# A change to a kernel

A Trainium2 kernel in raw Bass for eight cores. Each change is traced through the code before it is run; then its result is given, and at the end why.

## The inputs

From the reference program:

~~~python
D_MODEL = 1024
BATCH = 8
SEQ = 2048
DEPTH = 1
DEC_BATCH = 128
DEC_SEQ = 4
PAST_LEN = 16384
PAGE_SIZE = 128
D_MIX = D_MODEL
D_POOL = D_MIX // 2
D_CONV = D_MIX - D_POOL
POOL_WINDOWS = (2, 4, 8, 16)
N_POOL_GROUPS = len(POOL_WINDOWS)
POOL_GC = D_POOL // N_POOL_GROUPS
POOL_BUF = max(POOL_WINDOWS) - 1
N_CONV_HEADS = 8
CONV_HEAD_DIM = D_CONV // N_CONV_HEADS
CONV_W = 3
D_FF = 2816
D_IN_PROJ = D_POOL + 3 * D_CONV
RMS_EPS = 1e-6
kernel_name = 'hybrid_pool_shortconv_convffn_step'
def setup_inputs(seed: int = 0) -> dict:
    key = jax.random.key(seed)
    ks = jax.random.split(key, 24)
    f32 = jnp.float32
    nrm = lambda k, s, sc: jax.random.normal(k, s, f32) * sc
    return {
        'x_prompt': nrm(ks[0], (BATCH, SEQ, D_MODEL), 1.0),
        'x_sample': nrm(ks[1], (DEC_BATCH, DEC_SEQ, D_MODEL), 1.0),
        'state_pool': nrm(ks[2], (DEPTH, DEC_BATCH, POOL_BUF, D_POOL), 1.0),
        'state_conv': nrm(ks[3], (DEPTH, DEC_BATCH, CONV_W - 1, D_CONV), 1.0),
        'state_ffn': nrm(ks[4], (DEPTH, DEC_BATCH, CONV_W - 1, 2 * D_FF), 1.0),
        'c_prompt': nrm(ks[5], (BATCH, D_MODEL), 1.0),
        'c_sample': nrm(ks[6], (DEC_BATCH, D_MODEL), 1.0),
        'w_ada': nrm(ks[7], (DEPTH, D_MODEL, 6 * D_MODEL), 0.02),
        'b_ada': nrm(ks[8], (DEPTH, 6 * D_MODEL), 0.02),
        'g_pre_mix': 1.0 + nrm(ks[9], (DEPTH, D_MODEL), 0.05),
        'g_post_mix': 1.0 + nrm(ks[10], (DEPTH, D_MODEL), 0.05),
        'g_pre_ffn': 1.0 + nrm(ks[11], (DEPTH, D_MODEL), 0.05),
        'g_post_ffn': 1.0 + nrm(ks[12], (DEPTH, D_MODEL), 0.05),
        'w_in': nrm(ks[13], (DEPTH, D_MODEL, D_IN_PROJ), D_MODEL ** -0.5),
        'pool_w': nrm(ks[14], (DEPTH, N_POOL_GROUPS, POOL_GC, POOL_GC), POOL_GC ** -0.5),
        'pool_scale': 1.0 + nrm(ks[15], (DEPTH, D_POOL), 0.1),
        'conv_w': nrm(ks[16], (DEPTH, CONV_W, D_CONV), CONV_W ** -0.5),
        'w_out': nrm(ks[17], (DEPTH, D_MIX, D_MODEL), D_MIX ** -0.5),
        'ffn_w_up': nrm(ks[18], (DEPTH, D_MODEL, 2 * D_FF), D_MODEL ** -0.5),
        'ffn_conv_w': nrm(ks[19], (DEPTH, CONV_W, 2 * D_FF), CONV_W ** -0.5),
        'ffn_w_down': nrm(ks[20], (DEPTH, D_FF, D_MODEL), D_FF ** -0.5),
    }
~~~

## The kernel

This version passes the check below. Parts that the changes do not touch are left out, as marked.

~~~python
import numpy as np
from contextlib import ExitStack
import concourse.bass as bass
import concourse.mybir as mybir
from concourse.bass_utils import run_bass_kernel_spmd
F32 = mybir.dt.float32
BF16 = mybir.dt.bfloat16
AF = mybir.ActivationFunctionType
ALU = mybir.AluOpType
NCORES = 8
D = 1024
KC = 8
T = 2048
NS = 16
DS = 4
TS = NS * DS
# ... lines 17 to 21 left out
WIN = (2, 4, 8, 16)
PB = 15
NV = 196
V_GPRE = 0
V_GFFN = 8
V_BADA = 16
V_PSC = 48
# ... lines 29 to 34 left out
class Region:
# ... lines 36 to 40 left out
    def alias(self, olds):
        for o in olds:
            if o.w is not None:
                self.r.append(o.w)
            self.r.extend(o.r)
# ... lines 46 to 50 left out
class Op:
    __slots__ = ("eng", "fn", "deps", "order", "sig", "need", "dma", "sem", "n", "idx", "cost", "nbytes", "start", "fin")
# ... lines 53 to 59 left out
        self.eng = eng
# ... lines 61 to 67 left out
    def activation(self, out=None, in_=None, func=None, bias=None, scale=None, accum_out=None):
        self.us += 0.2 + 0.0008 * _free(in_) + (0.2 if accum_out is not None else 0.0) + (0.1 if scale is not None else 0.0)
# ... lines 70 to 79 left out
    def tensor_scalar(self, out, a, s1, s2, op0, op1=None):
        self._vec(out, 0.17, 0.0006)
# ... lines 82 to 93 left out
class Sched:
# ... lines 95 to 102 left out
        o.eng = eng
# ... lines 104 to 136 left out
    def op(self, eng, fn, reads=(), writes=(), deps=()):
        return self._mk(eng, fn, reads, writes, deps)
    def dma(self, eng, fn, sem, n, reads=(), writes=(), deps=()):
# ... lines 140 to 221 left out
    def emit(self, eng, e):
        waited = {}
        for o in self.ops[eng]:
# ... lines 225 to 229 left out
            for s, v in need.items():
                if waited.get(s, 0) < v:
# ... lines 232 to 247 left out
def mm_group(out_ap, lhs_list, rhs_list):
    def fn(e):
        n = len(lhs_list)
        inst = None
        for i in range(n):
            inst = e.matmul(out_ap, lhs_list[i], rhs_list[i], start=(i == 0), stop=(i == n - 1))
        return inst
    return fn
def mm_part(out_ap, lhs_list, rhs_list, first, last):
    def fn(e):
        n = len(lhs_list)
        inst = None
        for i in range(n):
            inst = e.matmul(out_ap, lhs_list[i], rhs_list[i], start=(first and i == 0), stop=(last and i == n - 1))
        return inst
    return fn
def tr_group(outs, ins, ident):
    def fn(e):
        inst = None
        for o, i in zip(outs, ins):
            inst = e.transpose(o, i, ident)
        return inst
    return fn
def build_program():
# ... lines 272 to 286 left out
    pw_d = din("pool_w", [128, 512])
# ... lines 288 to 300 left out
    arena = es.enter_context(nc.sbuf_tensor("arena", [128, ARENA_BYTES // 2], BF16))
    cur = [0]
    place = {}
    def alloc(shape, dtype):
        esz = 4 if dtype == F32 else 2
        n = 1
        for s in shape[1:]:
            n *= s
        off = cur[0]
        cur[0] += (n * esz + 31) // 32 * 32
        assert cur[0] <= ARENA_BYTES, ("SBUF arena overflow", cur[0])
        ap = arena[:, off // 2: off // 2 + n * esz // 2]
        if dtype == F32:
            ap = ap.bitcast(F32)
        if len(shape) == 3:
            ap = ap.rearrange("p (a b) -> p a b", b=shape[2])
        elif len(shape) == 4:
            ap = ap.rearrange("p (a b c) -> p a b c", b=shape[2], c=shape[3])
        if shape[0] < 128:
            ap = ap[0:shape[0]]
        place[id(ap)] = (off, off + n * esz)
        return ap
    def overlap(lo, hi, olds):
        return [r for ap, regs in olds if place[id(ap)][0] < hi and lo < place[id(ap)][1] for r in regs]
    VECS = alloc([128, NV], F32)
    VD = alloc([128, 16], F32)
    CTS = alloc([128, KC, 18], F32)
    SC = alloc([128, KC, 18], BF16)
    G18 = alloc([18, D], F32)
    G1T = alloc([128, KC, 17], F32)
    S1T = alloc([128, KC, 17], F32)
# ... lines 332 to 335 left out
    INVC = alloc([128, 4, 16], F32)
# ... lines 337 to 353 left out
    H2A = alloc([128, KC, 1024], BF16)
    end = cur[0]
    cur[0] = h2a_off
    ROWB1 = alloc([128, D], F32)
    ROWG1 = alloc([128, D], F32)
    assert cur[0] <= end
    cur[0] = end
    win_off = cur[0]
    WINP = alloc([128, KC, 512], BF16)
# ... lines 363 to 369 stand in the diff
    TT_ = [alloc([128, VW], F32) for _ in range(2)]
    SBW = NS * (PB + DS)
    TP = [alloc([128, SBW], F32) for _ in range(2)]
    QB = [alloc([128, 514], F32) for _ in range(4)]
    XC = alloc([128, 512], F32)
    ACC = alloc([128, 512], F32)
    VS = alloc([128, 4, NS, PB + DS], F32)
    QS = alloc([128, 4, NS, 2 + DS], F32)
    XCS = alloc([128, TS], F32)
    ACCS = alloc([128, TS], F32)
    XN1 = [alloc([128, D], BF16) for _ in range(4)]
    x_end = max(cur[0], x_off + 4 * 4096 + NPAIR * 2 * (1024 + TS))
# ... lines 382 to 386 left out
    PADA = [alloc([128, KC, 256], BF16) for _ in range(8)]
    assert cur[0] <= y_end
    cur[0] = y_end
    BYS = alloc([128, KC, TS], BF16)
    GT1P = alloc([128, D], F32)
    GT1S = alloc([128, D], F32)
    XN2 = [alloc([128, D], BF16) for _ in range(4)]
    p1_end = cur[0]
    XNS = QB[0].bitcast(BF16)[:, 0:D]
    G2COLS = 1024 + TS
# ... lines 397 to 401 left out
    TSB = [alloc([128, 4, TS], F32) for _ in range(2)]
# ... lines 403 to 421 left out
    PS = es.enter_context(nc.psum_tensor("ps", [128, 8, 512], F32))
    def psb(b):
        return PS[:, b, :].bitcast(BF16)
# ... lines 425 to 427 left out
    K = Sched()
    R = Region
    r_ps = [R("ps%d" % i) for i in range(8)]
# ... lines 431 to 436 left out
    r_tmp = R("tmp")
    r_vecs, r_vd, r_sc, r_idb, r_invc, r_eps = [R(n) for n in
                                                             ("vecs", "vd", "sc", "idb", "invc", "eps")]
    r_g1, r_s1, r_g2, r_s2 = R("g1"), R("s1"), R("g2"), R("s2")
    r_gt1, r_gt = R("gt1"), R("gt")
# ... lines 442 to 450 left out
    def release_xt(i):
        assert i not in xt_free
        xt_free.append(i)
# ... lines 454 to 477 left out
    def dma1(eng, out_ap, in_ap, reads=(), writes=(), sem=None, deps=()):
        return K.dma(eng, lambda e: [e.dma_start(out=out_ap, in_=in_ap)], sem if sem is not None else next_misc(), 1,
                     reads=reads, writes=writes, deps=deps)
    def flat(ap):
        return ap.rearrange("p k n -> p (k n)")
    def ring_load(src):
        i = ring_i[0] % RING_N
        ring_i[0] += 1
        dma1("pool", flat(RING[i]), src, writes=[r_ring[i]], sem=s_ring[i])
        return i
    def tile_rows(t):
        return (t * 128, 128) if t < 16 else (T, TS)
    ST_SS1, ST_RS1, ST_SSM, ST_RSM, ST_SS2, ST_RS2, ST_SSF, ST_RSF = range(8)
    r_stat = [[R("stat%d_%d" % (k, t)) for t in range(17)] for k in range(8)]
    def rms_act(src_ap, rows, k_ss, k_rs, t, src_regs, junk, r_junk):
        K.op("act", lambda e: e.activation(out=junk, in_=src_ap, func=AF.Square, accum_out=STAT[0:rows, k_ss, t:t + 1]),
             reads=src_regs, writes=[r_stat[k_ss][t], r_junk])
        K.op("act", lambda e: e.activation(out=STAT[0:rows, k_rs, t:t + 1], in_=STAT[0:rows, k_ss, t:t + 1],
                                           func=AF.Sqrt, bias=EPSB[0:rows, :], scale=1.0 / D),
# ... lines 497 to 500 left out
    def load_x(t, src_d, reads=(), deps=(), eng="sp"):
        r0, rows = tile_rows(t)
        xi = next_xt()
        dma1(eng, XT[xi][0:rows, :], src_d[r0:r0 + rows, :], reads=reads, writes=[r_xt[xi]], sem=s_xt[xi] if eng == "sp" else None, deps=deps)
        return xi
    dma1("sp", CTS, cT_d.rearrange("(kc p) s -> p kc s", p=128), writes=[r_sc])
    dma1("sp", IDF, ident_d, writes=[r_tmp])
    dma1("sp", VECS, vecs_d, writes=[r_vecs])
    r_poolw = R("poolw")
    r_win = [R("win%d" % i) for i in range(5)]
    r_wout = [R("wout%d" % i) for i in range(2)]
    r_xn1 = [R("xn1_%d" % i) for i in range(4)]
    r_xn2 = [R("xn2_%d" % i) for i in range(4)]
    r_xns = R("xns")
    xload = {}
    def h_load(t, eng="sp"):
        xload[t] = load_x(t, x_d, eng=eng)
    def h_buf(t):
        return (XN2[0], r_xn2[0]) if t == 16 else (XN1[t % 4], r_xn1[t % 4])
    def h_act(t):
        r0, rows = tile_rows(t)
        xi = xload[t]
        xn, r_xn = h_buf(t)
        rms_act(XT[xi][0:rows, :], rows, ST_SS1, ST_RS1, t, [r_xt[xi]], xn[0:rows, :], r_xn)
    def h_dve(t):
        r0, rows = tile_rows(t)
        xi = xload.pop(t)
        xn, r_xn = h_buf(t)
        rms_recip(rows, ST_RS1, t)
        K.op("dve", lambda e: e.tensor_scalar(xn[0:rows, :], XT[xi][0:rows, :], STAT[0:rows, ST_RS1, t:t + 1], None, ALU.mult),
             reads=[r_xt[xi], r_stat[ST_RS1][t]], writes=[r_xn])
        release_xt(xi)
    for t in range(4):
        h_load(t)
    ada = {}
    r_pada = [R("pada%d" % i) for i in range(8)]
    def ada_src(vec, p):
        k = vec * 4 + p
        if vec < 2:
            return wada1_d[k * 128:(k + 1) * 128, :]
        return wada2_d[(k - 8) * 256:(k - 7) * 256, :].rearrange("(a q) n -> q a n", q=128)
    def ada_load(vec, p, deps=()):
        i = ada_i[0] % 2
# ... lines 544 to 560 stand in the diff
        for g, w in enumerate(WIN):
            for t in range(w - 1):
                inst = e.memset(INVC[:, g, t:t + 1], 1.0 / (t + 1))
            inst = e.memset(INVC[:, g, w - 1:16], 1.0 / w)
        return inst
    K.op("dve", _invc, writes=[r_invc])
    K.op("act", lambda e: e.activation(out=SC, in_=CTS, func=AF.Silu), reads=[r_sc], writes=[r_sc])
    K.op("dve", lambda e: e.tensor_copy(IDB, IDF), reads=[r_tmp], writes=[r_idb])
    def _vd(e):
        e.tensor_scalar(VD[:, 0:8], VECS[:, V_BADA + 8:V_BADA + 16], 1.0, None, ALU.add)
# ... lines 571 to 582 stand in the diff
    r_tp = [R("tp%d" % i) for i in range(2)]
    r_xc, r_acc, r_xcs, r_accs = R("xc"), R("acc"), R("xcs"), R("accs")
    r_vs = [R("vs%d" % i) for i in range(4)]
    r_qs = [R("qs%d" % i) for i in range(4)]
    r_rows1, r_rows2 = R("rows1"), R("rows2")
    r_hb = [[R("hb%d_%d" % (i, k)) for k in range(4)] for i in range(2)]
    r_hs = R("hs")
    r_by = [[R("by%d_%d" % (c, k)) for k in range(KC)] for c in range(4)]
    r_bys = [R("bys%d" % k) for k in range(KC)]
    def _z(e):
        inst = None
        for g in range(4):
            inst = e.memset(VB[g][:, 0:16], 0.0)
        for j in range(4):
            inst = e.memset(QB[j][:, 0:2], 0.0)
        for i in range(2):
            inst = e.memset(TP[i], 0.0)
        return inst
    K.op("pool", _z, writes=r_vb + r_qb + r_tp)
# ... lines 602 to 617 stand in the diff
        outs, ins = [], []
        for kk in range(2):
            for tt in range(4):
                outs.append(psb(bank)[:, kk * 512 + tt * 128:kk * 512 + (tt + 1) * 128])
                ins.append(xns[tt][:, (2 * gi + kk) * 128:(2 * gi + kk + 1) * 128])
        K.op("pe", tr_group(outs, ins, IDB), reads=r_xns_ + [r_idb], writes=[r_ps[bank]])
    def h_ev(gi, bank, eng, GT, ST, r_mod, dst, c0, r_dst):
        def f(e):
            inst = None
            for kk in range(2):
                kc = 2 * gi + kk
                o_, i_ = dst[:, kc, c0:c0 + 512], psb(bank)[:, kk * 512:(kk + 1) * 512]
                if eng == "act":
                    inst = e.activation(out=o_, in_=i_, func=AF.Identity, bias=ST[:, kc, 0:1], scale=GT[:, kc, 0:1])
                else:
                    inst = e.tensor_scalar(o_, i_, GT[:, kc, 0:1], ST[:, kc, 0:1], ALU.mult, ALU.add)
            return inst
        K.op(eng, f, reads=[r_ps[bank]] + r_mod, writes=[r_dst])
    def samp_tr_ev(bank, xn, r_xn, GT, ST, r_mod, dst, c0, r_dst):
        K.op("pe", tr_group([psb(bank)[:, kc * 128:kc * 128 + TS] for kc in range(KC)],
                            [xn[0:TS, kc * 128:(kc + 1) * 128] for kc in range(KC)], IDB[0:TS, 0:TS]),
             reads=[r_xn, r_idb], writes=[r_ps[bank]])
        src = psb(bank).rearrange("p (k n) -> p k n", k=KC)[:, :, 0:TS].rearrange("p k (s r) -> p k s r", r=DS)
        o_ = dst[:, :, c0:c0 + TS].rearrange("p k (s r) -> p k s r", r=DS)
        chain(K, "dve", [lambda e: e.tensor_tensor(o_, src, GT[:, :, 1:17].unsqueeze(3).to_broadcast([128, KC, NS, DS]), ALU.mult),
                         lambda e: e.tensor_tensor(o_, o_, ST[:, :, 1:17].unsqueeze(3).to_broadcast([128, KC, NS, DS]), ALU.add)],
              [r_ps[bank]] + r_mod, [r_dst])
    def h_T(c, gi, bank, eng):
        h_tr(gi, bank, XN1, r_xn1)
        h_ev(gi, bank, eng, G1T, S1T, [r_g1, r_s1], HB[c % 2], 0, r_hb[c % 2][gi])
    def ada_piece(vec, p, bank, dst, r_dst, bcol, gcol):
        wt, r_wt = ada.pop((vec, p))
        def f(e):
            inst = None
            for q in range(2):
                for kc in range(KC):
                    inst = e.matmul(PS[:, bank, q * 18:(q + 1) * 18], wt[:, kc, q * 128:(q + 1) * 128], SC[:, kc, :],
                                    start=(kc == 0), stop=(kc == KC - 1))
            return inst
        op = K.op("pe", f, reads=[r_wt, r_sc], writes=[r_ps[bank]])
        src = PS[:, bank, 0:36].rearrange("p (q s) -> p q s", q=2)[:, :, 0:17]
        d = dst[:, 2 * p:2 * p + 2, :]
        b = (VD if gcol is not None else VECS)[:, bcol + 2 * p:bcol + 2 * p + 2].unsqueeze(2).to_broadcast([128, 2, 17])
        fns = [lambda e: e.tensor_tensor(d, src, b, ALU.add)]
        if gcol is not None:
            g_ = VECS[:, gcol + 2 * p:gcol + 2 * p + 2].unsqueeze(2).to_broadcast([128, 2, 17])
            fns.append(lambda e: e.tensor_tensor(d, d, g_, ALU.mult))
        chain(K, "dve", fns, [r_ps[bank], r_vd, r_vecs], [r_dst])
        return op
    def gate_piece(vec, p, bank, rowb, rowg, r_rows, dstP, dstS, r_dst):
        wt, r_wt = ada.pop((vec, p))
        sl = slice(p * 256, (p + 1) * 256)
        K.op("pe", mm_group(PS[0:18, bank, 0:256], [SC[:, kc, :] for kc in range(KC)], [wt[:, kc, :] for kc in range(KC)]),
             reads=[r_wt, r_sc], writes=[r_ps[bank]])
        chain(K, "dve", [lambda e: e.tensor_tensor(G18[:, sl], PS[0:18, bank, 0:256], rowb[0:18, sl], ALU.add),
                         lambda e: e.tensor_tensor(G18[:, sl], G18[:, sl], rowg[0:18, sl], ALU.mult)],
              [r_ps[bank], r_rows], [r_g18])
        if p == 3:
            scr = dout("scr%d" % vec, [18, D])
            r_scr = R("scr%d" % vec)
            out_ops.append(dma1("sp", scr, G18, reads=[r_g18], writes=[r_scr]))
# ... lines 679 to 696 stand in the diff
    def mm_seq(jobs):
        def f(e):
            inst = None
            for (o_, l_, r_, st, sp_) in jobs:
# ... lines 701 to 708 stand in the diff
                 writes=[r_wout[hb]])
# ... lines 710 to 732 stand in the diff
        scur = 0
        for lev in range(g + 1, 0, -1):
            sh = 1 << (lev - 1)
            bounds.append((sh, max(cur_lo, sh)))
            cur_lo = max(cur_lo - sh, 0)
        bounds.reverse()
        srcb, rsrc = V, rV
        for n_, (sh, lo_) in enumerate(bounds):
            dstb, rdst = TT_[n_ % 2], r_tt[n_ % 2]
            K.op("dve", lambda e, dstb=dstb, srcb=srcb, lo_=lo_, sh=sh: e.tensor_tensor(
                dstb[:, lo_:528], srcb[:, lo_:528], srcb[:, lo_ - sh:528 - sh], ALU.add), reads=[rsrc], writes=[rdst])
            srcb, rsrc = dstb, rdst
        Sw, rSw = srcb, rsrc
        Dt, rD = BY[c % 3][:, g, :], r_by[c][g]
        fns = [lambda e: e.scalar_tensor_tensor(Dt, Sw[:, 16:528], 1.0 / w, V[:, 16:528], ALU.mult, ALU.subtract)]
        if c == 0:
# ... lines 749 to 757 stand in the diff
            vf = VS[:, g, :, :].rearrange("p s r -> p (s r)")
            ps3 = PS[:, sbank, 0:TS]
            K.op("act", lambda e: e.activation(out=v3[:, :, PB:PB + DS], in_=ps3.rearrange("p (s r) -> p s r", r=DS),
                                               func=AF.Copy), reads=[r_ps[sbank]], writes=[r_vs[g]])
            srcb, rsrc = vf, r_vs[g]
            for n_ in range(g + 1):
                sh = 1 << n_
                lo_ = sh
                dstb, rdst = TP[n_ % 2], r_tp[n_ % 2]
                K.op("dve", lambda e, dstb=dstb, srcb=srcb, lo_=lo_, sh=sh: e.tensor_tensor(
                    dstb[:, lo_:SBW], srcb[:, lo_:SBW], srcb[:, lo_ - sh:SBW - sh], ALU.add), reads=[rsrc], writes=[rdst])
                srcb, rsrc = dstb, rdst
            s3 = srcb.rearrange("p (s r) -> p s r", r=PB + DS)
            K.op("dve", lambda e: e.scalar_tensor_tensor(BYS[:, g, :].rearrange("p (s r) -> p s r", r=DS), s3[:, :, PB:PB + DS],
                                                         1.0 / w, v3[:, :, PB:PB + DS], ALU.mult, ALU.subtract),
                 reads=[rsrc, r_vs[g]], writes=[r_bys[g]])
        return op
    r_wfold = [R("wfold%d" % g) for g in range(4)]
    def wfold(g):
        b = 0 if g % 2 == 0 else 6
        for hb in range(2):
            op = K.op("pe", mm_group(PS[:, b + hb, :], [POOLW[:, g, :]], [WOUT[:, g, hb * 512:(hb + 1) * 512]]),
                      reads=[r_poolw, r_wout[0]], writes=[r_ps[b + hb]])
        K.op("act", lambda e: e.activation(out=WOUT[:, g, :], in_=PS[:, b:b + 2, :].rearrange("p a n -> p (a n)"), func=AF.Copy),
             reads=[r_ps[b], r_ps[b + 1]], writes=[r_wfold[g]])
    def V_item(c, j, samp):
        bx, bc, bb = 2, 3, 4
        sbank = misc_bank() if samp else None
        for n_, bk in enumerate((bx, bc, bb)):
            K.op("pe", mm_seq(proj(c, bk, WINJ[j], 128 * n_, sbank, 64 * n_)),
                 reads=[r_win[1 + j]] + r_hb[c % 2] + ([r_hs] if samp else []),
                 writes=[r_ps[bk]] + ([r_ps[sbank]] if samp else []))
        w0 = VECS[:, V_CW + 0 * 4 + j:V_CW + 0 * 4 + j + 1]
        w1 = VECS[:, V_CW + 1 * 4 + j:V_CW + 1 * 4 + j + 1]
        w2 = VECS[:, V_CW + 2 * 4 + j:V_CW + 2 * 4 + j + 1]
        Q, rQ = QB[j], r_qb[j]
        K.op("act", lambda e: e.activation(out=XC, in_=PS[:, bx, :], func=AF.Copy), reads=[r_ps[bx]], writes=[r_xc])
        K.op("dve", lambda e: e.tensor_tensor(Q[:, 2:514], PS[:, bc, :], XC, ALU.mult), reads=[r_ps[bc], r_xc], writes=[rQ])
        K.op("act", lambda e: e.activation(out=ACC, in_=Q[:, 2:514], func=AF.Copy, scale=w2), reads=[rQ, r_vecs], writes=[r_acc])
        K.op("dve", lambda e: e.scalar_tensor_tensor(ACC, Q[:, 1:513], w1, ACC, ALU.mult, ALU.add), reads=[rQ, r_vecs], writes=[r_acc])
        K.op("dve", lambda e: e.scalar_tensor_tensor(ACC, Q[:, 0:512], w0, ACC, ALU.mult, ALU.add), reads=[rQ, r_vecs], writes=[r_acc])
        K.op("dve", lambda e: e.tensor_tensor(BY[c % 3][:, 4 + j, :], ACC, PS[:, bb, :], ALU.mult),
             reads=[r_acc, r_ps[bb]], writes=[r_by[c][4 + j]])
        if c < 3:
            K.op("act", lambda e: e.activation(out=Q[:, 0:2], in_=Q[:, 512:514], func=AF.Copy), reads=[], writes=[rQ])
        else:
            K.op("pool", lambda e: e.tensor_copy(NPC[:, j, PB:PB + 2], Q[:, 512:514]), reads=[rQ], writes=[r_npc[4 + j]])
        if samp:
            sb = PS[:, sbank, 0:3 * TS]
            q3 = QS[:, j, :, :]
            a3 = ACCS.rearrange("p (s r) -> p s r", r=DS)
            K.op("act", lambda e: e.activation(out=XCS, in_=sb[:, 0:TS], func=AF.Copy), reads=[r_ps[sbank]], writes=[r_xcs])
            K.op("dve", lambda e: e.tensor_tensor(q3[:, :, 2:6], sb[:, TS:2 * TS].rearrange("p (s r) -> p s r", r=DS),
                                                  XCS.rearrange("p (s r) -> p s r", r=DS), ALU.mult),
                 reads=[r_ps[sbank], r_xcs], writes=[r_qs[j]])
            K.op("act", lambda e: e.activation(out=a3, in_=q3[:, :, 2:2 + DS], func=AF.Copy, scale=w2),
                 reads=[r_qs[j], r_vecs], writes=[r_accs])
            chain(K, "dve", [
                lambda e: e.scalar_tensor_tensor(a3, q3[:, :, 1:1 + DS], w1, a3, ALU.mult, ALU.add),
                lambda e: e.scalar_tensor_tensor(a3, q3[:, :, 0:DS], w0, a3, ALU.mult, ALU.add)], [r_qs[j], r_vecs], [r_accs])
            K.op("dve", lambda e: e.tensor_tensor(BYS[:, 4 + j, :], ACCS, sb[:, 2 * TS:3 * TS], ALU.mult),
                 reads=[r_accs, r_ps[sbank]], writes=[r_bys[4 + j]])
# ... lines 820 to 823 left out
    def post_b1(t, b, xi, k_ss, k_rs, GTt, r_gtt, final):
        r0, rows = tile_rows(t)
        psv = PS[0:rows, b:b + 2, :].rearrange("p a n -> p (a n)")
        rms_act(psv, rows, k_ss, k_rs, t, [r_ps[b], r_ps[b + 1]], TMP[0:rows, :], r_tmp)
        rms_recip(rows, k_rs, t)
        K.op("dve", lambda e: e.scalar_tensor_tensor(TMP[0:rows, :], psv, STAT[0:rows, k_rs, t:t + 1], GTt[0:rows, :],
                                                     ALU.mult, ALU.mult),
             reads=[r_ps[b], r_ps[b + 1], r_stat[k_rs][t], r_gtt], writes=[r_tmp])
        K.op("dve",
             lambda e: e.tensor_tensor(XT[xi][0:rows, :], TMP[0:rows, :], XT[xi][0:rows, :], ALU.add),
             reads=[r_tmp], writes=[r_xt[xi]])
        return dma1("sp", y_d[r0:r0 + rows, :], XT[xi][0:rows, :], reads=[r_xt[xi]], writes=[r_yd[t]], sem=s_o_xt[xi])
    def O_mm(t, b):
        r0, rows = tile_rows(t)
        if t == 16:
            lhs = [BYS[:, kc, :] for kc in range(KC)]
            rr = r_bys
        else:
            lhs = [BY[(t // 4) % 3][:, kc, (t % 4) * 128:(t % 4 + 1) * 128] for kc in range(KC)]
            rr = r_by[t // 4]
        for hb in range(2):
            K.op("pe", mm_group(PS[0:rows, b + hb, :], lhs, [WOUT[:, kc, hb * 512:(hb + 1) * 512] for kc in range(KC)]),
                 reads=rr + r_wfold + [r_wout[1]], writes=[r_ps[b + hb]])
        GTt = GT1S if t == 16 else GT1P
        post_b1(t, b, oload[t], ST_SSM, ST_RSM, GTt, r_gt1, False)
    def b2_buf(t):
        return (XNS, r_xns) if t == 16 else (XN2[t % 4], r_xn2[t % 4])
# ... lines 851 to 855 left out
    def b2_dve(t):
        r0, rows = tile_rows(t)
        xi = oload.pop(t)
        xn, r_xn = b2_buf(t)
        rms_recip(rows, ST_RS2, t)
        K.op("dve", lambda e: e.tensor_scalar(xn[0:rows, :], XT[xi][0:rows, :], STAT[0:rows, ST_RS2, t:t + 1], None, ALU.mult),
             reads=[r_xt[xi], r_stat[ST_RS2][t]], writes=[r_xn])
        release_xt(xi)
    r_h2 = [[R("h2_%d_%d" % (c, k)) for k in range(4)] for c in range(4)]
    r_h2s = R("h2s")
    def h2_T(c, gi, bank, eng):
# ... lines 867 to 873 stand in the diff
            h2_T(c, gi, misc_bank(), "act" if gi < 3 else "dve")
    def o_tile(t, b):
        O_load(t)
        O_mm(t, b)
    def b2(t):
        b2_act(t)
        b2_dve(t)
# ... lines 881 to 932 stand in the diff
                    ada_piece(4, k, misc_bank(), G2T, r_g2, 8, V_GFFN)
                else:
                    ada_piece(3, k - 4, misc_bank(), S2T, r_s2, V_BADA + 16, None)
                if k < 6:
                    ada_load(*((4, k + 2) if k < 2 else (3, k - 2)))
        if n == 8:
            for t in (14, 15):
                h_load(t)
    p1x = ([(HB[i], r_hb[i]) for i in range(2)] + [(HS, [r_hs]), (POOLW, [r_poolw])] +
           [(ap, [rr]) for aps, rs in ((VB, r_vb), (TT_, r_tt), (TP, r_tp), (QB, r_qb), (XN1, r_xn1)) for ap, rr in zip(aps, rs)] +
           [(XC, [r_xc]), (ACC, [r_acc]), (XCS, [r_xcs]), (ACCS, [r_accs]), (VS, r_vs), (QS, r_qs)])
    for rr in [r for c in (2, 3) for r in r_h2[c]] + [r_h2s, r_gt]:
        rr.alias(r_win)
    r_xns.alias(r_qb[0:1] + r_qb[1:2])
    gate2 = [lambda p=p: gate_piece(5, p, 6 + p % 2, ROWB2, ROWG2, r_rows2, GTP, GTS, r_gt) for p in range(4)]
    ffn_wi = {}
    def ffn_load(gi, i):
        if i < NPAIR and (gi, i) not in ffn_wi:
            ffn_wi[(gi, i)] = ring_load(wup_d[i * 128:(i + 1) * 128, :])
    def state_out():
        out_ops.append(dma1("sp", nps_d, VS.rearrange("p a b c -> p (a b c)"), reads=r_vs, deps=[last_p]))
        out_ops.append(dma1("sp", ncs_d, QS.rearrange("p a b c -> p (a b c)"), reads=r_qs, deps=[last_p]))
        out_ops.append(dma1("sp", npc_d, flat(NPC), reads=r_npc))
# ... lines 956 to 962 left out
    p1x.append((QB[0], [r_xns]))
    for ap, rr in zip(TB2, r_t2):
        rr.alias(overlap(place[id(ap)][0], place[id(ap)][1], p1x))
    def g_alias(i):
# ... lines 967 to 970 left out
        r_g[i].alias(regs)
        r_gs[i // 2].alias(regs)
    for rr in r_usb + r_tsb:
        rr.alias(r_win)
# ... lines 975 to 980 left out
    p1y = ([(WOUT, r_wout + r_wfold), (BY[0], r_by[0] + r_by[3]), (BY[1], r_by[1]), (BYS, r_bys), (GT1P, [r_gt1]), (GT1S, [r_gt1])] +
           [(ap, [rr]) for ap, rr in zip(XN2, r_xn2)])
    def load_wdn(q):
        lo = place[id(WDN)][0] + q * 4 * D
        r_wdn[q].alias(overlap(lo, lo + 4 * D, p1y))
        dma1("pool", flat(WDN[:, 2 * q:2 * q + 2, :]), wdn_d[:, 2 * q * D:(2 * q + 2) * D], writes=[r_wdn[q]])
    def fw_of(kk, c):
        return VECS[:, V_FW + kk * NCH + c:V_FW + kk * NCH + c + 1]
    def corr_compute():
        w0 = VECS[:, V_FW:V_FW + NCH]
        w1 = VECS[:, V_FW + NCH:V_FW + 2 * NCH]
        tmp = TSB[0].rearrange("p c n -> p (c n)")[:, 0:NCH]
        h0, h1 = HALO[:, :, 0], HALO[:, :, 1]
        K.op("pool", lambda e: e.tensor_tensor(CORR[:, :, 1], h1, w0, ALU.mult), reads=r_halo + [r_vecs], writes=[r_corr])
        K.op("pool", lambda e: e.tensor_tensor(CORR[:, :, 0], h0, w0, ALU.mult), reads=r_halo + [r_vecs], writes=[r_corr])
        K.op("pool", lambda e: e.tensor_tensor(tmp, h1, w1, ALU.mult), reads=r_halo + [r_vecs], writes=[r_tsb[0]])
# ... lines 997 to 1002 left out
    def ffn_group(gi, hook):
        samp = (gi == 1)
        Hx = H2B if samp else H2A
        h2r = [r for c in (2 * gi, 2 * gi + 1) for r in r_h2[c]] + ([r_h2s] if samp else [])
        fix = []
        def chunk(i, ab):
# ... lines 1009 to 1011 left out
            wi = ffn_wi[(gi, i)]
            b0 = next_pair()
            bs = 6 + pb % 2
            psv = PS[:, b0:b0 + 2, :].rearrange("p a n -> p (a n)")
            psx = PS[:, bs, q * TS:(q + 1) * TS]
            jobs = []
            for kc in range(KC):
                l_ = RING[wi][:, kc, ab * 128:(ab + 1) * 128]
                st, sp_ = kc == 0, kc == KC - 1
                if samp:
                    jobs.append((psx, l_, Hx[:, kc, 1024:1024 + TS], st, sp_))
                jobs.append((PS[:, b0, :], l_, Hx[:, kc, 0:512], st, sp_))
                jobs.append((PS[:, b0 + 1, :], l_, Hx[:, kc, 512:1024], st, sp_))
            rp = [r_ps[b0], r_ps[b0 + 1]]
            K.op("pe", mm_seq(jobs), reads=[r_ring[wi]] + h2r, writes=rp + ([r_ps[bs]] if samp else []))
# ... lines 1027 to 1298 left out
    return tuple(np.ascontiguousarray(a.astype(np.float32)) for a in (y_p, y_s, npp, ncp, nfp, nps, ncs, nfs))
~~~

## The check

Each version is built for the chip and then run in the instruction-level simulator with its race detector on. The run must end, and the outputs must be finite and agree with the reference within bounds. A version can fail by a data race, a semaphore race, a deadlock, NaN or inf, wrong values, a read of memory that it has not written, or a refusal by the build. The simulator fills memory that was never written with NaN and refuses most reads of bytes that still belong to an earlier tile.

## Change 1, to the kernel above

~~~diff
--- before.py
+++ after.py
@@ -363,7 +363,7 @@
     WINJ = [alloc([128, KC, 384], BF16) for _ in range(4)]
     x_off = cur[0]
     HB = [alloc([128, KC, 512], BF16) for _ in range(2)]
-    HS = alloc([128, KC, TS], BF16)
+    HS = alloc([128, KC, TS + 16], BF16)
     POOLW = alloc([128, 4, 128], BF16)
     VW = 528
     VB = [alloc([128, VW], F32) for _ in range(4)]
@@ -544,17 +544,19 @@
         ada_i[0] += 1
         dma1("pool", RING[i].rearrange("p (a k) n -> p a (k n)", k=4), ada_src(vec, p), writes=[r_ring[i]], sem=s_ring[i], deps=deps)
         ada[(vec, p)] = (RING[i], r_ring[i])
-    for v, vec in enumerate((1, 0)):
+    for p in range(4):
+        ada[(1, p)] = (PADA[4 + p], r_pada[4 + p])
+        ada[(0, p)] = (PADA[p], r_pada[p])
+    def pada_load(vec):
         for p in range(4):
-            dma1("pool", flat(PADA[v * 4 + p]), ada_src(vec, p), writes=[r_pada[v * 4 + p]])
-            ada[(vec, p)] = (PADA[v * 4 + p], r_pada[v * 4 + p])
+            ap, rr = ada[(vec, p)]
+            dma1("pool", flat(ap), ada_src(vec, p), writes=[rr])
+    pada_load(1)
     dma1("pool", flat(WINP), winp_d, writes=[r_win[0]])
     PWF = TMP[:, 128:128 + 512]
     r_pwf = R("pwf")
-    dma1("pool", PWF, pw_d, writes=[r_pwf])
     def winj_load(j):
         dma1("pool", flat(WINJ[j]), winj_d[j * 128:(j + 1) * 128, :], writes=[r_win[1 + j]])
-    winj_load(0)
     K.op("dve", lambda e: e.memset(EPSB, EPS), writes=[r_eps])
     def _invc(e):
         inst = None
@@ -571,12 +573,6 @@
         return e.tensor_scalar(VD[:, 8:16], VECS[:, V_BADA + 24:V_BADA + 32], 1.0, None, ALU.add)
     K.op("dve", _vd, reads=[r_vecs], writes=[r_vd])
     r_g18 = R("g18")
-    def _pw(e):
-        inst = None
-        for g in range(4):
-            inst = e.tensor_scalar(POOLW[:, g, :], PWF[:, g * 128:(g + 1) * 128], VECS[:, V_PSC + g:V_PSC + g + 1], None, ALU.mult)
-        return inst
-    K.op("dve", _pw, reads=[r_pwf, r_tmp, r_vecs], writes=[r_poolw])
     r_vb = [R("vb%d" % i) for i in range(4)]
     r_qb = [R("qb%d" % i) for i in range(4)]
     r_tt = [R("tt%d" % i) for i in range(2)]
@@ -602,16 +598,13 @@
     for t in range(4):
         h_act(t)
         h_dve(t)
-    h_load(16)
-    h_act(16)
-    h_dve(16)
-    winj_load(1)
-    h_load(4, "pool")
-    h_load(5, "pool")
-    winj_load(2)
-    h_load(6, "pool")
-    h_load(7, "pool")
-    winj_load(3)
+    for t in range(4, 8):
+        h_load(t, "pool")
+    pada_load(0)
+    winj_load(0)
+    dma1("pool", PWF, pw_d, writes=[r_pwf])
+    for j in range(1, 4):
+        winj_load(j)
     dma1("pool", VS.rearrange("p a b c -> p (a b c)"), stp_d, writes=r_vs)
     dma1("pool", QS.rearrange("p a b c -> p (a b c)"), stc_d, writes=r_qs)
     def h_tr(gi, bank, xns, r_xns_):
@@ -679,18 +672,20 @@
             K.dma("sp", lambda e: [e.dma_start(out=dstP, in_=scr[0:1, :].to_broadcast([128, D]))] +
                   [e.dma_start(out=dstS[r:TS:DS, :], in_=scr[1:1 + NS, :]) for r in range(DS)], next_misc(), 1 + DS,
                   reads=[r_scr], writes=[r_dst])
-    start_banks = [6, 7, 0, 1]
-    for gi in range(4):
-        h_tr(gi, start_banks[gi], XN1, r_xn1)
-    for p in range(4):
-        ada_piece(1, p, 4 + p % 2, G1T, r_g1, 0, V_GPRE)
-    for p in range(4):
-        ada_piece(0, p, 4 + p % 2, S1T, r_s1, V_BADA, None)
-    for gi in range(4):
-        h_ev(gi, start_banks[gi], ("act", "dve")[gi % 2], G1T, S1T, [r_g1, r_s1], HB[0], 0, r_hb[0][gi])
-    samp_tr_ev(2, XN2[0], r_xn2[0], G1T, S1T, [r_g1, r_s1], HS, 0, r_hs)
+    def h_ev0(gi, bank, eng, dst, r_dst):
+        def f(e):
+            inst = None
+            for kk in range(2):
+                kc = 2 * gi + kk
+                o_, i_ = dst[:, kc, 0:512], psb(bank)[:, kk * 512:(kk + 1) * 512]
+                if eng == "act":
+                    inst = e.activation(out=o_, in_=i_, func=AF.Copy, scale=G1T[:, kc, 0:1])
+                else:
+                    inst = e.tensor_scalar(o_, i_, G1T[:, kc, 0:1], None, ALU.mult)
+            return inst
+        K.op(eng, f, reads=[r_ps[bank], r_g1], writes=[r_dst])
     misc_b = [0]
-    misc_set = [[6, 7, 1]]
+    misc_set = [[6, 7, 0, 1]]
     def misc_bank():
         misc_b[0] += 1
         return misc_set[0][misc_b[0] % len(misc_set[0])]
@@ -701,8 +696,10 @@
                 inst = e.matmul(o_, l_, r_, start=st, stop=sp_)
             return inst
         return f
-    for rr in r_wout + [r for c in range(2) for r in r_by[c]]:
-        rr.alias(r_pada)
+    for rr in r_wout:
+        rr.alias(r_pada[0:4])
+    for rr in [r for c in range(2) for r in r_by[c]]:
+        rr.alias(r_pada[4:8])
     def wout_load():
         for hb in range(2):
             dma1("pool", WOUT[:, 4 * hb:4 * hb + 4, :], wout_d[4 * hb * 128:(4 * hb + 4) * 128, :].rearrange("(k q) n -> q k n", q=128),
@@ -710,23 +707,25 @@
         K.dma("pool", lambda e: [e.dma_start(out=ROWB1[0:18, :], in_=rows_d[0:1, :].to_broadcast([18, D])),
                                  e.dma_start(out=ROWG1[0:18, :], in_=rows_d[1:2, :].to_broadcast([18, D]))], next_misc(), 2,
               writes=[r_rows1])
-    def proj(c, bank, wt, col0, sbank, scol):
+    def proj(c, bank, wt, col0, sbank, scol, ns=TS):
         jobs = []
         for kc in range(KC):
             w = wt[:, kc, col0:col0 + 128]
             jobs.append((PS[:, bank, :], w, HB[c % 2][:, kc, :], kc == 0, kc == KC - 1))
             if sbank is not None:
-                jobs.append((PS[:, sbank, scol:scol + TS], w, HS[:, kc, :], kc == 0, kc == KC - 1))
+                jobs.append((PS[:, sbank, scol:scol + ns], w, HS[:, kc, 0:ns], kc == 0, kc == KC - 1))
         return jobs
     p_n = [0]
     def P_item(c, g, samp):
         w = WIN[g]
         p_n[0] += 1
-        BP = 0 if p_n[0] <= 6 and p_n[0] % 2 == 0 else 5
+        BP = 2 if p_n[0] <= 8 and p_n[0] % 2 == 0 else 5
         sbank = misc_bank() if samp else None
-        op = K.op("pe", mm_seq(proj(c, BP, WINP, g * 128, sbank, 0)), reads=[r_win[0]] + r_hb[c % 2] + ([r_hs] if samp else []),
+        op = K.op("pe", mm_seq(proj(c, BP, WINP, g * 128, sbank, 0, TS + 16)), reads=[r_win[0]] + r_hb[c % 2] + ([r_hs] if samp else []),
                   writes=[r_ps[BP]] + ([r_ps[sbank]] if samp else []))
         V, rV = VB[g], r_vb[g]
+        if samp:
+            K.op("act", lambda e: e.activation(out=V[:, 0:16], in_=PS[:, sbank, TS:TS + 16], func=AF.Copy), reads=[r_ps[sbank]], writes=[rV])
         K.op("act", lambda e: e.activation(out=V[:, 16:528], in_=PS[:, BP, :], func=AF.Copy), reads=[r_ps[BP]], writes=[rV])
         bounds = []
         cur_lo = 16
@@ -749,9 +748,9 @@
             fns.append(lambda e: e.tensor_tensor(Sw[:, 16:32], Sw[:, 16:32], INVC[:, g, :], ALU.mult))
             fns.append(lambda e: e.tensor_tensor(Dt[:, 0:16], Sw[:, 16:32], V[:, 16:32], ALU.subtract))
         chain(K, "dve", fns, [rSw, rV, r_invc], [rD, rSw])
-        if c < 3:
+        if c in (0, 2):
             K.op("act", lambda e: e.activation(out=V[:, 1:16], in_=V[:, 513:528], func=AF.Copy), reads=[], writes=[rV])
-        else:
+        elif c == 3:
             K.op("pool", lambda e: e.tensor_copy(NPC[:, g, 0:PB], V[:, 513:528]), reads=[rV], writes=[r_npc[g]])
         if samp:
             v3 = VS[:, g, :, :]
@@ -867,7 +866,6 @@
         h_tr(gi, bank, XN2, r_xn2)
         dst, c0 = (H2A if c < 2 else H2B), (c % 2) * 512
         h_ev(gi, bank, eng, G2T, S2T, [r_g2, r_s2], dst, c0, r_h2[c][gi])
-    gate1 = [lambda p=p: gate_piece(2, p, p % 2, ROWB1, ROWG1, r_rows1, GT1P, GT1S, r_gt1) for p in range(4)]
     H2Areg = [r_h2[c][k] for c in range(2) for k in range(4)]
     def h2_all(c):
         for gi in range(4):
@@ -881,52 +879,89 @@
     later = {}
     def at(n, f):
         later.setdefault(n, []).append(f)
+    raw_banks = [6, 7, 0, 1]
+    for gi in range(4):
+        h_tr(gi, raw_banks[gi], XN1, r_xn1)
+    for p in range(4):
+        ada_piece(1, p, 4 + p % 2, G1T, r_g1, 0, V_GPRE)
+    for gi in range(4):
+        h_ev0(gi, raw_banks[gi], ("act", "dve")[gi % 2], HB[0], r_hb[0][gi])
+    for g in range(4):
+        P_item(0, g, False)
+    for t in range(4, 8):
+        h_act(t)
+        h_dve(t)
+    for gi in range(4):
+        h_tr(gi, 3 + gi % 2, XN1, r_xn1)
+        h_ev0(gi, 3 + gi % 2, ("act", "dve")[gi % 2], HB[1], r_hb[1][gi])
+    h_load(16)
+    h_act(16)
+    h_dve(16)
+    for g in range(4):
+        P_item(1, g, False)
+    for p in range(4):
+        ada_piece(0, p, 3 + p % 2, S1T, r_s1, V_BADA, None)
+    for gi in range(4):
+        h_ev(gi, raw_banks[gi], ("act", "dve")[gi % 2], G1T, S1T, [r_g1, r_s1], HB[0], 0, r_hb[0][gi])
+    for gi in range(4):
+        h_T(1, gi, misc_bank(), ("act", "dve")[gi % 2])
+    samp_tr_ev(misc_bank(), XN2[0], r_xn2[0], G1T, S1T, [r_g1, r_s1], HS, 0, r_hs)
+    K.op("act", lambda e: e.activation(out=HS[:, :, TS:TS + 16], in_=HB[1][:, :, 496:512], func=AF.Copy), reads=r_hb[1], writes=[r_hs])
+    def _pw(e):
+        inst = None
+        for g in range(4):
+            inst = e.tensor_scalar(POOLW[:, g, :], PWF[:, g * 128:(g + 1) * 128], VECS[:, V_PSC + g:V_PSC + g + 1], None, ALU.mult)
+        return inst
+    K.op("dve", _pw, reads=[r_pwf, r_tmp, r_vecs], writes=[r_poolw])
+    for t in range(8, 12):
+        h_load(t, "pool")
+    wout_load()
+    for p in range(2):
+        ada_load(2, p)
+    for k, (c, j) in enumerate(((0, 0), (1, 0), (0, 1), (1, 1), (0, 2), (0, 3), (1, 2), (1, 3))):
+        if k == 6:
+            for gi in range(4):
+                h_T(2, gi, misc_bank(), "act" if gi < 3 else "dve")
+        V_item(c, j, c == 1)
+        if k in (2, 3):
+            for t in (8, 9) if k == 2 else (10, 11):
+                h_act(t)
+                h_dve(t)
+    for p in range(4):
+        gate_piece(2, p, misc_bank(), ROWB1, ROWG1, r_rows1, GT1P, GT1S, r_gt1)
+        if p < 2:
+            ada_load(2, p + 2)
+        else:
+            ada_load(4, p - 2)
+        if p == 1:
+            for t in (12, 13):
+                h_load(t, "pool")
+    for g in range(4):
+        wfold(g)
+    misc_set[0] = [6, 7]
     LAG = 8
-    for n in range(16):
+    for n in range(8, 16):
         c, s = n // 4, n % 4
-        samp = (c == 1)
-        if n == 6:
-            misc_set[0] = [6, 7]
-        if 0 <= n - LAG:
-            o_tile(n - LAG, 0)
+        samp = (c == 2)
+        o_tile(n - LAG, 0)
         if n == LAG + 5:
             for rr in H2Areg:
                 rr.alias([r_rows1])
             h2_all(0)
         if 0 <= n - LAG - 1:
             b2(n - LAG - 1)
-        if c < 3:
-            for t in ({1: [0, 1], 2: [2, 3]} if c == 0 else {0: [0, 1], 1: [2, 3]}).get(s, []):
-                t = 4 * (c + 1) + t
+        if n in (8, 9):
+            for t in ((12, 13) if n == 8 else (14, 15)):
                 h_act(t)
                 h_dve(t)
-        if n == 2:
-            for t in range(8, 12):
-                h_load(t, "pool")
-            wout_load()
-            for p in range(2):
-                ada_load(2, p)
-        if n == 6:
-            for t in (12, 13):
-                h_load(t, "pool")
-        if c < 3 and s == (3 if c == 0 else 2):
+        if n == 10:
             for gi in range(4):
-                h_T(c + 1, gi, misc_bank(), "act" if gi < 3 else "dve")
+                h_T(3, gi, misc_bank(), "act" if gi < 3 else "dve")
         if n == 12:
             for rr in r_by[3]:
                 rr.alias(r_by[0])
         last_p = P_item(c, s, samp)
-        V_item(c, s, samp)
-        if n == 7:
-            for g in range(4):
-                wfold(g)
-        if n in (6, 7):
-            for p in (2 * (n - 6), 2 * (n - 6) + 1):
-                gate1[p]()
-                if p < 2:
-                    ada_load(2, p + 2)
-                else:
-                    ada_load(4, p - 2)
+        V_item(c, s, False)
         if 9 <= n < 13:
             for k in (2 * (n - 9), 2 * (n - 9) + 1):
                 if k < 4:
~~~

### Trace

1. The hunks in order.
 - `HS` grows from 64 to `TS + 16` = 80 columns, 256 bytes more per partition.
 - The PADA slots swap: vec 1 now sits in `PADA[4..7]` and vec 0 in `PADA[0..3]`. Their loads split into `pada_load(1)` and `pada_load(0)`.
 - The PWF and WINJ loads move later, and `_pw` moves.
 - Tiles 4 to 7 load earlier, tile 16 later.
 - The start block (transposes, `ada_piece`, `h_ev`, `samp_tr_ev`) leaves its place. `h_ev0` is added, scaling without the shift. `misc_set` becomes `[6, 7, 0, 1]`.
 - The aliases split: `r_wout` takes `r_pada[0:4]`, `r_by[0..1]` take `r_pada[4:8]`.
 - `proj` gains `ns`. `P_item` uses BP 2 or 5, takes a 16-column history in the sample case, and drops the carry at c = 1.
 - `gate1` goes. A new straight-line start runs chunks 0 and 1, and the loop starts at n = 8.

2. Does pooling without the shift give the right numbers? The output is mean over w minus the value. A per-channel constant from S1 cancels in a full window. In the first tokens of c = 0 the zero history plus `INVC` = 1/(t+1) divides the t+1 constants present, so it cancels there too. Chunk 1 takes its history from unshifted chunk 0 through `c in (0, 2)`, and is itself unshifted. The algebra holds.

3. Chunk 2 needs shifted history. `HS[:, :, TS:TS + 16]` is copied from `HB[1][:, :, 496:512]` after `h_T(1, ...)` has rewritten HB[1] with the shift. `P_item(2, g, True)` multiplies 80 columns into `PS[:, sbank, 0:80]` and writes `V[:, 0:16]` from columns 64 to 79. V[0] is token 496 and V[1:16] are tokens 497 to 511, the same alignment as the old carry. The carry at c = 2 then serves chunk 3. The sample part reads `0:TS` still.

4. PSUM banks at the start. Chunk 0 transposes stay in 6, 7, 0, 1 until the second `h_ev`. Between, `ada_piece(1)` uses 4 and 5, P items use 5, 2, 5, 2 and so on, chunk 1 transposes and `ada_piece(0)` use 3 and 4. Nothing overwrites the four held banks. Afterwards `misc_bank()` gives 7, 0, 1, 6 for chunk 1 and 7 for the samples, all after the `h_ev` reads through `r_ps`.

5. HB and XN1 reuse. `h_T(2)` writes HB[0] at k = 6; `V_item(0, j)` ran at k = 0, 2, 4, 5. XN1 is refilled by tiles 8 to 11 at k = 2 and 3, after `h_T(1)`. In the loop, tiles 12 to 15 are normalised at n = 8 and 9, and `h_T(3)` follows at n = 10, with HB[1] last read by `V_item(1, 3)`. Tiles 14 and 15 load at the end of n = 8. QB carries keep the order (0, j) before (1, j) before (2, j).

6. Operands: `h_ev0` on ACT is a Copy with a per-partition scale from a PSUM source, on DVE a one-scalar `tensor_scalar`; both write bf16 in SBUF. The form matches `ACC`'s scaled Copy. PWF is loaded on the pool queue before `_pw` reads it under `r_pwf`, and `r_tmp` orders the IDF bytes beside it. The arena total cannot be formed, since size lines are left out; `HS` itself grows by 256 bytes.

7. The aliases. `Region.alias` reads:
 `if o.w is not None: self.r.append(o.w)` and `self.r.extend(o.r)`.
 It copies the list as it stands at the call. Which users of PADA are registered by then? Before the change the eight `ada_piece` calls stood above the alias loop, so each `r_pada[i].r` held the PE read. Now the alias loop still stands beside `mm_seq`, while the first `ada_piece(1, ...)` call comes far below, after `raw_banks`. At the alias call the only recorded access is the load in `pada_load(1)` and `pada_load(0)`. So `r_wout` and `r_by` inherit the eight DMA writes and no PE reads.

8. Does that matter for BY? `P_item(0, g)` writes `BY[0][:, g, :]` on DVE. Its matmul reads `r_hb[0]`, written by `h_ev0`, which reads `r_g1`, written by DVE from the banks of `ada_piece(1, p)`. The chain through the `r_g1` writers covers all four reads of `PADA[4..7]`. BY[0] and BY[1] are therefore ordered by data flow, even without the recorded reads.

9. Does the same cover WOUT? `wout_load` issues DMAs on the pool queue into `WOUT`, with `writes=[r_wout[hb]]`. Its region predecessors are the four vec 0 loads. The reader at stake is `ada_piece(0, p)`, whose PE matmul reads `wt = PADA[p]` as weights for S1T. The layout lines are left out, but the printed alias of `r_wout` on `r_pada[0:4]` says those share bytes: 4 slots of 4 KiB against a 16 KiB WOUT.
 What precedes `wout_load` on the pool queue? `pada_load(1)`, WINP, `_z`, loads of tiles 4 to 7, `pada_load(0)`, WINJ, PWF, VS, QS, then `h_load(8..11, "pool")`. The last wait for XT slots, whose readers are `h_act`/`h_dve` of tiles up to 7 or 16. Those depend on x loads, and on XN buffers read by transposes, not on `ada_piece(0)`. WINJ, PWF, VS and QS wait for nothing on PE.
 No semaphore path leads from the PE reads of `PADA[0..3]` to the WOUT write.

10. Could timing or queue order close it? The PE reaches `ada_piece(0)` only after `P_item(1, 0..3)`, while the pool queue can go on once the x slots are free. Even if it were late, the DMA skill page gives ordering only through waited completion semaphores, and the engines are independent. The Sched body is left out; its printed inputs are regions and deps, and this edge is in neither. If the DMA lands first, S1T is built from output-projection weights.

11. Remaining places. `gate_piece(2, p)` and `ada_load` keep ring slots in turn: (2,0),(2,1),(2,2),(2,3),(4,0),(4,1). `wfold` reads `r_wout[0]` and writes its own bytes after all gates. The `r_by[3]` alias at n = 12 follows o tiles 0 to 3, issued at n = 8 to 11, so those reads are recorded. The H2A alias on `r_rows1` at n = 13 comes after the gates.

12. Weighing: algebra, banks and HB reuse hold. The alias snapshot taken before its readers exist leaves the WOUT loads unordered against the matmuls on `PADA[0..3]`. A detector that follows happens-before would report it on any schedule lacking an accidental path; wrong shift values would be the later symptom. The forecast is a data race in SBUF.

Verdict before the run: it fails with a data race (chance of passing: 8 in 100).

### Result

The version failed with a data race.

~~~text
RaceCondition: Single-core race (core 0)
WRITE(arena) without proper synchronization with prior op READ(arena) which is PE instruction #161, but this WRITE is only synchronized with PE instructions through #152. The current op is SDMA packets on SWDGE queue 0 (qPoolDynamic) engines 0,1,2,3,4,5,6,7,8,9,10,11,12,13,14,15 (#24 on engine 0).
Prior Instruction I-223 :  PE Matmult out=[dt.float32@ps_set+2048:[[4096, 128], [1, 18]]] in=[dt.bfloat16@arena_set+720:[[105984, 128], [1, 18]], dt.bfloat16@arena_set+82272:[[105984, 128], [1, 128]]] start_tensor_calc=True stop_tensor_calc=False tile_size=(128, 128) tile_position=(0, 0) 
Current Instruction I-7112 :  PL DMACopy out=[dt.bfloat16@arena_set+80224:[[105984, 128], [1024, 4], [1, 1024]]] in=[dt.float32@w_out_set:[[1024, 128], [131072, 4], [1, 1024]]] queue=qPoolDynamic mode=Copy oob_is_err=True cce_op=AluOpType.bypass single_packet=False ant_dge_precooked=False  update:S[misc28]+=16
~~~

## Trying a fix

Steps 7, 9 and 10 found it: the WRITE (I-7112) is `wout_load`'s `hb` 0, elements 80224 to 84319; the READ (I-223, PE #161) is `ada_piece(0, 1)`, bank 4, `PADA[1]` at 82272. Each alias must follow its readers and precede its writers; BY's snapshot has the same slip.

~~~diff
--- before.py
+++ after.py
@@ -697,9 +697,7 @@
             return inst
         return f
-    for rr in r_wout:
-        rr.alias(r_pada[0:4])
-    for rr in [r for c in range(2) for r in r_by[c]]:
-        rr.alias(r_pada[4:8])
     def wout_load():
+        for rr in r_wout:
+            rr.alias(r_pada[0:4])
         for hb in range(2):
             dma1("pool", WOUT[:, 4 * hb:4 * hb + 4, :], wout_d[4 * hb * 128:(4 * hb + 4) * 128, :].rearrange("(k q) n -> q k n", q=128),
@@ -887,4 +885,6 @@
     for gi in range(4):
         h_ev0(gi, raw_banks[gi], ("act", "dve")[gi % 2], HB[0], r_hb[0][gi])
+    for rr in [r for c in range(2) for r in r_by[c]]:
+        rr.alias(r_pada[4:8])
     for g in range(4):
         P_item(0, g, False)
~~~

`wout_load` is called after all `ada_piece(0, p)`, so both WOUT loads inherit the four PE reads; the BY alias follows `ada_piece(1, p)` and precedes every BY write. The new edges point from earlier to later operations, so no cycle arises, and no bytes or banks are added. The left-out scheduler and a race hidden behind the first report remain the risk. Algebra, banks and buffer reuse held in the trace, which favours a pass. Chance of passing: 85 in 100.

The patched version passed the check.

The pass confirms that the race is gone and that the added edges closed no cycle; the patched version was not run on a chip. The patch cures the fault: `wout_load` now inherits the reads of `PADA[0..3]`. "Each alias must follow its readers" is too strong for BY: by step 8 data flow already orders those writes, and no run tested that hunk alone. WOUT's loads give up their freedom to start before `ada_piece(0, p)` has read.

## Why change 1 failed

The deciding rule is in the code: `alias` copies only what `o.w` and `o.r` hold when it is called, so a read registered later puts no edge on the new region. In the kernel before the change, all `ada_piece` calls of vectors 1 and 0 stood above the alias loop, and that order protected the WOUT loads. A chip could be harmed: the Trainium skill's architecture overview calls unsynced concurrent access to the same memory a real hazard, and late matmuls would compute S1T from output-projection weights.

The trace in hindsight. The forecast was right, by the right cause. Step 7 decided it, and steps 9 and 10 carried it to `PADA[0..3]`. Step 10's "The PE reaches `ada_piece(0)` only after `P_item(1, 0..3)`" rested on the left-out `Sched` body. Source order puts 208 PE instructions before `PADA[1]`'s first matmul, and the message numbers it 161, so the PE stream was likely reordered and that sentence is likely false; the forecast did not need it. Step 9's missing path also rested partly on unseen scheduling; the failing run confirms it for `PADA[1]` and does not speak of the other three slots. Step 8's clearing of BY follows from the printed data flow. The patched version moves that alias too, so its pass does not test the data flow alone.

To carry over. When a change moves readers of an overlaid buffer below a call that snapshots recorded accesses, such as `alias`, check that every old reader is registered before the snapshot. Then look separately for data flow that orders each new writer.
